# A change to a kernel

A Trainium2 kernel in Tile for eight cores. Each change is traced through the code before it is run; then its result is given, and at the end why.

## The inputs

From the reference program:

~~~python
D_MODEL = 1024
BATCH = 1
SEQ = 1024
DEPTH = 1
N_NSA_HEADS = 8
N_KV_HEADS = 2
GQA_GROUP = N_NSA_HEADS // N_KV_HEADS
HEAD_DIM = 64
NSA_WIDTH = N_NSA_HEADS * HEAD_DIM
KV_WIDTH = N_KV_HEADS * HEAD_DIM
N_BRANCHES = 3
N_GATES = N_BRANCHES * N_NSA_HEADS
CMP_BLOCK = 32
CMP_STRIDE = 16
CMP_HIDDEN = 4 * HEAD_DIM
SLC_BLOCK = 64
SLC_TOPK = 16
N_LOCAL_BLOCKS = 2
WINDOW = 512
Q_BLOCK = 128
GMLP_WIDTH = D_MODEL - NSA_WIDTH
N_GMLP_GROUPS = 8
GMLP_GROUP_DIM = GMLP_WIDTH // N_GMLP_GROUPS
GMLP_CHUNK = 128
IN_WIDTH = NSA_WIDTH + 6 * KV_WIDTH + N_GATES + 2 * GMLP_WIDTH
D_FF = ((8 * D_MODEL + 3 * 256 - 1) // (3 * 256)) * 256
N_BUCKETS = 32
REL_MAX_DISTANCE = 128
RMS_EPS = 1e-6
LN_EPS = 1e-5
kernel_name = "nsa_gmlp_parallel_hybrid"
gather_blocks = jax.vmap(jax.vmap(lambda blocks, ix: blocks[ix]))
_drawn_inputs = setup_float32
def setup_float32(seed: int = 0) -> dict:
    key = jax.random.key(0)
    ks = jax.random.split(key, 20)
    f32 = jnp.float32
    L = DEPTH
    def nrm(k, shape, scale):
        return jax.random.normal(k, shape, f32) * scale
    def gain(k, shape):
        return 1.0 + 0.05 * jax.random.normal(k, shape, f32)
    return {
        "x": nrm(ks[0], (BATCH, SEQ, D_MODEL), 1.0),
        "rel_bias": nrm(ks[1], (N_BUCKETS, N_NSA_HEADS), 0.5),
        "norm_mix_pre": gain(ks[2], (L, D_MODEL)),
        "norm_mix_post": gain(ks[3], (L, D_MODEL)),
        "norm_ffn_pre": gain(ks[4], (L, D_MODEL)),
        "norm_ffn_post": gain(ks[5], (L, D_MODEL)),
        "w_in": nrm(ks[6], (L, D_MODEL, IN_WIDTH), D_MODEL ** -0.5),
        "cmp_pos_k": nrm(ks[7], (L, CMP_BLOCK, HEAD_DIM), 0.1),
        "cmp_w1_k": nrm(ks[8], (L, CMP_BLOCK * HEAD_DIM, CMP_HIDDEN), (CMP_BLOCK * HEAD_DIM) ** -0.5),
        "cmp_w2_k": nrm(ks[9], (L, CMP_HIDDEN, HEAD_DIM), CMP_HIDDEN ** -0.5),
        "cmp_pos_v": nrm(ks[10], (L, CMP_BLOCK, HEAD_DIM), 0.1),
        "cmp_w1_v": nrm(ks[11], (L, CMP_BLOCK * HEAD_DIM, CMP_HIDDEN), (CMP_BLOCK * HEAD_DIM) ** -0.5),
        "cmp_w2_v": nrm(ks[12], (L, CMP_HIDDEN, HEAD_DIM), CMP_HIDDEN ** -0.5),
        "gmlp_ln_g": gain(ks[13], (L, GMLP_WIDTH)),
        "gmlp_ln_b": nrm(ks[14], (L, GMLP_WIDTH), 0.02),
        "gmlp_w_s": nrm(ks[15], (L, N_GMLP_GROUPS, GMLP_CHUNK, GMLP_CHUNK), GMLP_CHUNK ** -0.5),
        "gmlp_b_s": gain(ks[16], (L, N_GMLP_GROUPS, GMLP_CHUNK)),
        "w_out": nrm(ks[17], (L, D_MODEL, D_MODEL), D_MODEL ** -0.5),
        "w_gate_up": nrm(ks[18], (L, D_MODEL, 2 * D_FF), D_MODEL ** -0.5),
        "w_down": nrm(ks[19], (L, D_FF, D_MODEL), D_FF ** -0.5),
    }
def setup_float32(seed=0):
    import zlib
    import numpy as np
    out = dict(_drawn_inputs(seed))
    spreads = {}
    factors = {'cmp_pos_k': 8.0, 'gmlp_ln_b': 6.888}
    for name, (base, spread) in spreads.items():
        noise = np.random.default_rng([zlib.crc32(name.encode()), seed]).standard_normal(out[name].shape)
        drawn = base * np.exp(spread * noise) if base else spread * noise
        out[name] = jnp.asarray(drawn.astype(out[name].dtype))
    for name, factor in factors.items():
        out[name] = (out[name] * factor).astype(out[name].dtype)
    return out
def setup_inputs():
    return {k: jnp.asarray(v).astype(jnp.bfloat16) for k, v in setup_float32(0).items()}
~~~

## The kernel

This version passes the check below. Lines that stand in the diff are not repeated here, as marked.

~~~python
import math
import numpy as np
import ml_dtypes
import concourse.bass as bass
from concourse import mybir
from concourse.replica_groups import PhysicalAddress, get_dma_mask_from_physical, logical_to_physical_core_id
ACT = mybir.ActivationFunctionType
OP = mybir.AluOpType
AX = mybir.AxisListType
BF = mybir.dt.bfloat16
F32 = mybir.dt.float32
PSUM = bass.MemoryType.PSUM
DRAM = bass.MemoryType.DRAM
ALL = [list(range(8))]
NEG = -1e30
def input_shard_spec():
    return {
        "x": (None, ("core_a", "core_b", "hbm"), None),
        "rel_bias": (None, ("core_a", "core_b", "hbm")),
    }
def _bucket(d):
    n = np.maximum(d, 0)
    nf = np.maximum(n, 16).astype(np.float32)
    large = 16 + (np.log(nf / np.float32(16)) / np.float32(math.log(8.0)) * np.float32(16)).astype(np.int32)
    return np.where(n < 16, n, np.minimum(large, 31))
def _consts():
    eye = np.eye(128, dtype=np.float32)
    anti63 = np.zeros((128, 64), np.float32)
    for p in range(63):
        anti63[p, 62 - p] = 1
    oh = np.zeros((128, 128), np.float32)
    b = _bucket(np.arange(128))
    for n in range(128):
        oh[b[n], n] += 1
        oh[31, n] -= 1
    oh[32] = 1
    ohr = oh[:, ::-1]
    misc = np.concatenate([eye, eye[:, ::-1], anti63, oh, ohr], 1).astype(ml_dtypes.bfloat16)
# ... lines 39 to 45 stand in the diff
    V, S, G, T, SY = nc.vector, nc.scalar, nc.gpsimd, nc.tensor, nc.sync
    x_d = ins["x"][0]
    w_in = ins["w_in"][0]
    c_misc, c_e8 = _consts()
    misc_d = nc.inline_tensor(c_misc, "c_misc")
    e8_d = nc.inline_tensor(c_e8, "c_e8")
    with tc.sbuf_pool(name="sb", bufs=1) as P, tc.psum_pool(name="ps", bufs=2) as Q, \
            tc.tile_pool(name="dr", bufs=1, space=DRAM) as D, tc.manual_schedule():
        def sb(name, shape, dt=BF, **kw):
            return P.tile(shape, dt, name=name, **kw)
        def psA(dt=F32):
            return Q.tile([128, 1024], F32, name="psA", tag="A", bufs=2)
        def psB(shape=(128, 512), dt=F32, tag="B"):
            return Q.tile(list(shape), dt, name="ps" + tag, tag=tag, bufs=2 if tag == "B" else 1)
        def mm(o, l, r, start=True, stop=True):
            return T.matmul(o, l, r, start=start, stop=stop)
        def load(dst, src, after=None, eng=SY):
            d = eng.dma_start(dst, src)
            if after is not None:
                tc.add_manual_dep(d.ins, after.ins.name,
                                  mybir.DependencyInfo(mybir.DependencyClass.Sync, mybir.DependencyReason.DATA),
                                  reason="bulk load behind an exchange")
            return d
# ... lines 69 to 87 stand in the diff
        warm = sb("warm", [128, 128])
        V.memset(warm[:], 0.0)
        mhalf = sb("mhalf", [128, 1], F32)
        G.memset(mhalf[:], -0.5)
        tl = sb("tl", [33, 20])
        G.memset(tl[:], 0.0)
        G.memset(tl[32:33, 0:8], NEG)
        G.memset(tl[32:33, 19:20], NEG)
        edge = sb("edge", [128, 128])
        G.memset(edge[:], 0.0)
        G.affine_select(out=edge[:], in_=edge[:], pattern=[[-1, 128]], compare_op=OP.is_gt, fill=NEG, base=0,
                        channel_multiplier=1)
        def spin(n, ps):
            for _ in range(n):
                mm(ps[:, 0:512].rearrange("p (a b) -> p a b", a=4), warm[:], warm[:].unsqueeze(1).to_broadcast([128, 4, 128]))
        wps = psB(tag="F")
        spin(7, wps)
        junk = sb("junk", [128, 1024], tag="junk")
        ss = sb("ss", [128, 2], F32)
        S.activation(junk[:, 0:512], xt[:, 0:512], ACT.Square, scale=1 / 32, accum_out=ss[:, 0:1])
        V.scalar_tensor_tensor(junk[:, 512:1024], xt[:, 512:1024], 1 / 1024, xt[:, 512:1024], OP.mult, OP.mult,
                               accum_out=ss[:, 1:2])
        rs = sb("rs", [128, 1], F32)
        def rstd(dst, s2, eps=1e-6):
            V.scalar_tensor_tensor(dst, s2[:, 0:1], eps, s2[:, 1:2], OP.add, OP.add)
            G.tensor_tensor(dst, dst, mhalf[:], OP.pow)
        rstd(rs[:], ss)
        pg = psB((128, 16), BF)
        T.transpose(pg[:], gp[:], ident[0:16, 0:16])
        g8 = sb("g8", [128, 16], F32)
        V.tensor_copy(g8[:], pg[:])
        xs = sb("xs", [128, 1024], tag="xs")
        V.tensor_scalar(xs[:], xt[:], rs[:], None, OP.mult)
        spin(3, wps)
        v2 = sb("v2", [128, 8, 134], tag="v2")
        G.memset(v2[:, :, 64:65], 1.0)
        G.memset(v2[:, :, 129:134], 1.0)
# ... lines 125 to 137 stand in the diff
        transp(xT, xs, g8[:, 0:8])
        V.tensor_copy(tl[0:32, 8:9], tab[:])
        V.tensor_copy(tl[0:32, 18:19], tab[:])
        pw = psB(tag="B")
        mm(pw[0:16, 0:128], tl[:, 0:16], oh)
        mm(pw[32:36, 0:128], tl[:, 16:20], ohr)
        wfs = sb("wfs", [36, 128])
        V.tensor_copy(wfs[0:16], pw[0:16, 0:128])
        V.tensor_copy(wfs[32:36], pw[32:36, 0:128])
        wf = D.tile([16, 128], BF, name="wf")
        wr = D.tile([4, 128], BF, name="wr")
        SY.dma_start(wr[:], wfs[32:36])
        SY.dma_start(wf[:], wfs[0:16])
        hk = sb("hk", [128, 2, 128])
        SY.dma_start(hk[:, 0, :], bass.AP(wr.tensor, 256, [[1, 128], [1, 128]]))
        SY.dma_start(hk[:, 1, :], bass.AP(wr.tensor, 128, [[1, 128], [1, 128]]))
        cb = sb("cb", [63, 1024])
        SY.dma_start(cb[:], bass.AP(wf.tensor, 1, [[16, 63], [1, 1024]]))
        posr = sb("posr", [32, 128])
        load(posr[:, 0:64], ins["cmp_pos_k"][0], eng=S)
# ... lines 158 to 165 stand in the diff
        recQ = sb("recQ", [128, 2, 8, 128])
        recK = sb("recK", [128, 8, 128])
        c2 = sb("c2", [128, 2, 1040])
        rv = sb("rv", [128, 8, 134])
        lo, hi = slice(0, 64), slice(64, 128)
        V.memset(recQ[hi, 0], 0.0)
        V.memset(recQ[lo, 1], 0.0)
        spin(2, wps)
        pk = psB((128, 2, 128), tag="V")
        for t, c in enumerate((768, 1024)):
            for k in range(8):
                mm(pk[:, t, :], wA[:, k, c:c + 128], xT[:, k, :], k == 0, k == 7)
        ck = sb("ck", [128, 2, 128])
        V.tensor_copy(ck[:], pk[:])
        for t, dst in enumerate((lo, hi)):
            for g, src in enumerate((lo, hi)):
                V.tensor_copy(tk[dst, g * 4:g * 4 + 4, :], ck[src, t, :].unsqueeze(1).to_broadcast([64, 4, 128]))
        tq4 = tq[:].rearrange("p (t e) f -> p t e f", e=2)
        for t in range(2):
            pq = psA()[:, 0:256].rearrange("p (h f) -> p h f", h=2)
            for h in range(2):
                for k in range(8):
                    c = (t * 2 + h) * 128
                    mm(pq[:, h, :], wA[:, k, c:c + 128], xT[:, k, :], k == 0, k == 7)
            for e, src in enumerate((lo, hi)):
                for dst in (lo, hi):
                    o = tq4[dst, t * 2:t * 2 + 2, e, :]
                    if t:
                        S.mul(o, pq[src], 0.125)
                    else:
                        V.tensor_scalar(o, pq[src], 0.125, None, OP.mult)
        with tc.collective(replica_groups=ALL, shared_outs=[recQ[:], recK[:], c2[:], rv[:]], sems=3) as cc:
            n0 = cc.remote_dma_broadcast_einops(recK[:], tk[:], remote_sem=cc.sems[0], rearrange="R p S f -> S p R f")
            for br, rows in enumerate((lo, hi)):
                n0 += cc.remote_dma_broadcast_einops(recQ[rows, br], tq[rows], remote_sem=cc.sems[0],
                                                     rearrange="R p S f -> S p R f")
            pc = psB((128, 2, 128))
            for t, c in enumerate((512, 640)):
                for k in range(8):
                    mm(pc[:, t, :], wA[:, k, c:c + 128], xT[:, k, :], k == 0, k == 7)
            cv = sb("cv", [128, 2, 128])
# ... lines 207 to 213 stand in the diff
            for k in range(8):
                mm(pv[:, 0, 128:256], xT[:, k, :], wA[:, k, 1152:1280], k == 0, k == 7)
            for k in range(8):
                mm(pv[:, 1, 0:24], xT[:, k, :], wA[:, k, 1280:1304], k == 0, k == 7)
            gt = sb("gt", [128, 24], F32)
            S.activation(gt[:], pv[:, 1, 0:24], ACT.Tanh, scale=0.5)
            for b in range(2):
                dst = v2[:, :, b * 65:b * 65 + 64].rearrange("p (g r) d -> p g r d", g=2)
                src = pv[:, 0, b * 128:(b + 1) * 128].rearrange("p (g d) -> p g d", g=2)
                for g in range(2):
                    S.copy(dst[:, g], src[:, g, :].unsqueeze(1).to_broadcast([128, 4, 64]))
            V.tensor_scalar(v2[:, :, 130:133], gt[:].rearrange("p (h b) -> p h b", b=3), 0.5, 0.5, OP.mult, OP.add)
            n1 = 0
            for half, off in ((lo, 16), (hi, 0)):
                for kv in range(2):
                    n1 += cc.remote_dma_broadcast_einops(
# ... lines 230 to 236 stand in the diff
        w1 = {}
        w2 = {}
        for n in "kv":
            w1[n] = sb("w1" + n, [128, 16, 256], tag="w1" + n)
            src = ins["cmp_w1_" + n][0].rearrange("(b p d) h -> b d p h", b=2, p=16)
            for b in range(2):
                load(w1[n][b * 64:(b + 1) * 64], src[b], trig_c)
            w2[n] = sb("w2" + n, [128, 2, 64])
# ... lines 245 to 260 stand in the diff
        def load_gu(c, after):
            w = FW[c]
            wt = sb(f"wgu{c}", [128, 2, 8, w], tag=("wgu0", "wgu1", "wgu2", "wgu3", "wB", "w1v")[c])
            load(wt[:, 0], wgu[:, :, c * 512:c * 512 + w], after)
            load(wt[:, 1], wgu[:, :, 2816 + c * 512:2816 + c * 512 + w], after)
            wg.append(wt[:, 0])
            wu.append(wt[:, 1])
        for c in range(2):
            load_gu(c, trig_c)
        pp = psB((64, 64), BF)
        T.transpose(pp[:, 0:32], posr[:, 0:64], ident[0:32, 0:32])
# ... lines 272 to 277 stand in the diff
        def gproj_a(c):
            pu = psB(tag="F")
            for k in range(8):
                mm(pu[:], xT[:, k, :], wB[:, k, c - 1304:c - 792], k == 0, k == 7)
            xu = sb(f"xu{c}", [128, 512], tag=f"sg{int(c > 1304)}")
            sq = sb(f"xq{c}", [128, 512], F32, tag="junk" if c == 1304 else "xs")
            S.copy(xu[:], pu[:])
            S.activation(sq[:], pu[:], ACT.Square)
            G.tensor_scalar(sq[:], sq[:], 0.044715, 1.0, OP.mult, OP.add)
            G.tensor_tensor(sq[:], sq[:], xu[:], OP.mult)
            gx[c] = xu, sq
        def gproj_b(c):
            S.activation(gx[c][1][:], gx[c][1][:], ACT.Tanh, scale=math.sqrt(2 / math.pi))
        def gproj_c(c):
            xu, sq = gx[c]
            if c == 1304:
                V.scalar_tensor_tensor(zu[:], sq[:], 1.0, xu[:], OP.add, OP.mult)
                return
            V.scalar_tensor_tensor(sq[:], sq[:], 1.0, xu[:], OP.add, OP.mult)
            bst = sb("bst", [128, 6], F32)
            mv = sb("mv", [128, 2], F32)
            lr = sb("lr", [128, 1], F32)
            V.bn_stats(bst[:], sq[:])
            V.bn_aggr(mv[:], bst[:])
            G.tensor_scalar(lr[:], mv[:, 1:2], 4e-5, None, OP.add)
            G.tensor_tensor(lr[:], lr[:], mhalf[:], OP.pow)
            gx["ln"] = mv, lr
        def gproj_d():
            mv, lr = gx["ln"]
# ... lines 307 to 316 stand in the diff
                            channel_multiplier=1)
        def spatial_a2():
            pws = psB((128, 8, 128), BF, tag="F")
            for g in range(8):
                T.transpose(pws[:, g, :], wsr[:, g, :], ident)
# ... lines 322 to 336 stand in the diff
        kc = sb("kc", [64, 64])
        osw = sb("osw", [128, 8, 64], F32, tag="h1a")
        oc = sb("oc", [128, 8, 64], F32)
        oall = sb("oall", [128, 8, 64])
        LU = [[1, 0], [(0, 7)], [(1, 7)], [(0, 6)], [(1, 6)], [(0, 5)], [(1, 5)], [(0, 4)], [(1, 4)], [3], [2]]
        groups = ((0, 2), (5, 8), (2, 5))
        def count(br, i):
            return i + 1 if br == 0 else min(i, 4) + 1
        blocks = []
        for u, parts in enumerate(LU):
            for part in parts:
                for br, i in ([part] if isinstance(part, tuple) else [(0, part), (1, part)]):
                    blocks += [(u, br, i, n) for n in range(count(br, i))]
        chunks = [blocks[o:o + 4] for o in range(0, len(blocks), 4)]
        def logits_q(A, o, br, i):
            cnt = count(br, i)
            near = min(2, cnt)
            def qk(n, start, stop):
                mm(A[:, o + n * 128:o + (n + 1) * 128], recQ[:, br, i, :], recK[:, i - n, :], start, stop)
            for n in range(2, cnt):
                cut = br == 1 and n == 4
                qk(n, True, not cut)
                if cut:
                    mm(A[:, o + 512:o + 640], edge[:], ident, False, True)
            mm(A[:, o:o + near * 128], anti, hk[:, 0:near, :].rearrange("p n f -> p (n f)"), True, False)
            for n in range(near):
                qk(n, False, n == near - 1)
        def rowmaxes(u):
            A = psA()
            o = 0
            for part in LU[u]:
                if isinstance(part, tuple):
                    br, i = part
                    logits_q(A, 0, br, i)
                    V.tensor_reduce(negm[:, i, br:br + 1], A[:, 0:count(br, i) * 128], AX.X, OP.max, negate=True)
                    return
                step = 512 if part == 2 else (part + 1) * 128
                for br in range(2):
                    logits_q(A, o + br * step, br, part)
                V.tensor_reduce(negm[:, part, :],
                                A[:, o:o + 2 * step].rearrange("p (b f) -> p b f", b=2)[:, :, 0:(part + 1) * 128],
                                AX.X, OP.max, negate=True)
                o += 2 * step
        PT_ = {}
        def logits_k(c):
            t = psB()
            s = 0
            bl = chunks[c]
            while s < len(bl):
                _, br, i, _ = bl[s]
                e = s
                while e < len(bl) and bl[e][1:3] == (br, i):
                    e += 1
                m = e - s
                mm(t[:, s * 128:e * 128].rearrange("p (n f) -> p n f", n=m), negm[:, i, br:br + 1].to_broadcast([128, 128]),
                   ident.unsqueeze(1).to_broadcast([128, m, 128]), True, False)
                for k in range(s, e):
                    n = bl[k][3]
                    r = t[:, k * 128:(k + 1) * 128]
                    if n < 2:
                        mm(r, hk[:, n, :], anti, False, False)
                    if br == 1 and n == 4:
                        mm(r, ident, edge[:], False, False)
                    mm(r, recK[:, i - n, :], recQ[:, br, i, :], False, k == e - 1)
                s = e
            PT_[c] = sb("PT", [128, 4, 128], tag="PT", bufs=4)
            w = len(bl)
            S.activation(PT_[c][:, 0:w, :], t[:, 0:w * 128].rearrange("p (n f) -> p n f", n=w), ACT.Exp)
        av = {}
        def values(c):
# ... lines 407 to 418 stand in the diff
                    V.tensor_tensor(den[:, 0:m], den[:, 0:m], rv[:, g0:g1, 131:133], OP.mult)
                    ob = sb("ob", [128, 3, 2, 64], F32, tag="ob", bufs=2)
                    V.tensor_tensor(ob[:, 0:m], a[:, 0:m, :, 0:64],
                                    den[:, 0:m].unsqueeze(3).to_broadcast([128, m, 2, 64]), OP.mult)
# ... lines 423 to 429 stand in the diff
            V.tensor_copy(c2[hi, :, 1024:1040], pos[:, :, 16:32])
        def comp_b(kv):
            if kv == 0:
                cx["hp"] = psB((128, 4, 64), tag="F")
            n = "kv"[kv]
            blk = c2[:, kv, 16:1040].rearrange("p (c f) -> p c f", f=16)
            for t in range(2):
                for p in range(16):
                    mm(cx["hp"][:, kv * 2 + t, :], w1[n][:, p, t * 128:(t + 1) * 128], blk[:, :, p], p == 0, p == 15)
        def comp_c():
            hp = cx["hp"]
            hb = sb("hb", [128, 4, 63], F32, tag="junk")
            bias = sb("hbias", [128, 4], F32)
            V.tensor_copy(bias[:], hp[:, :, 63])
            V.tensor_tensor(hb[:], hp[:, :, 0:63], bias[:].unsqueeze(2).to_broadcast([128, 4, 63]), OP.add)
            sq = sb("sq", [128, 4, 63], F32, tag="zn")
            G.tensor_tensor(sq[:], hb[:], hb[:], OP.mult)
            G.tensor_scalar(sq[:], sq[:], 0.044715, 1.0, OP.mult, OP.add)
            G.tensor_tensor(sq[:], sq[:], hb[:], OP.mult)
            cx["hb"], cx["sq"] = hb, sq
        def comp_d():
            S.activation(cx["sq"][:], cx["sq"][:], ACT.Tanh, scale=math.sqrt(2 / math.pi))
            cx["hg"] = sb("hg", [128, 4, 63])
            V.scalar_tensor_tensor(cx["hg"][:], cx["sq"][:], 1.0, cx["hb"][:], OP.add, OP.mult)
        def comp_e():
            hg = cx["hg"]
            pc = psB((64, 2, 64), tag="F")
            for t in range(2):
                mm(pc[:, 0, 0:63], w2["k"][:, t, :], hg[:, t, :], t == 0, t == 1)
            for t in range(2):
                mm(pc[0:63, 1, :], hg[:, 2 + t, :], w2["v"][:, t, :], t == 0, t == 1)
            V.tensor_scalar(kc[:, 0:63], pc[:, 0, 0:63], 0.5, None, OP.mult)
            V.tensor_scalar(vc[:, 0:64], pc[0:63, 1, :], 0.5, None, OP.mult)
        def cb_a():
            Ac = psB((128, 8, 64), tag="F")
            for i in range(8):
                mm(Ac[:, i, 0:63], recQ[lo, 0, i, :], kc[:, 0:63], True, False)
                mm(Ac[:, i, 0:63], cb[:, i * 128:(i + 1) * 128], anti63, False, True)
            V.tensor_reduce(negc[:], Ac[:, :, 0:63], AX.X, OP.max, negate=True)
            V.memset(negc[0:31, 0:1], 0.0)
        def cb_b():
            At = psA()
            cx["PTc"] = sb("PTc", [63, 8, 128], tag="t2")
            for h in range(2):
                cols = slice(h * 512, h * 512 + 512)
                mm(At[0:63, cols].rearrange("p (n f) -> p n f", n=4), kc[:, 0:63], recQ[lo, 0, h * 4:h * 4 + 4, :], True, False)
                mm(At[0:63, cols], anti63, cb[:, cols], False, False)
            for i in range(8):
                mm(At[0:63, i * 128:(i + 1) * 128], negc[:, i:i + 1].to_broadcast([128, 63]), ident, False, i % 4 == 3)
            S.activation(cx["PTc"][:].rearrange("p n f -> p (n f)"), At[0:63, :], ACT.Exp)
        def cb_c():
            a = psA().rearrange("p (g f) -> p g f", g=2)[:, :, 0:260].rearrange("p g (n d) -> p g n d", n=4)
            for i in range(8):
                mm(a[:, i // 4, i % 4, :], cx["PTc"][:, i, :], vc[:])
            den = sb("denc", [128, 2, 4], F32)
            V.tensor_scalar(den[:], a[:, :, :, 64], 1e-30, None, OP.max)
            V.reciprocal(den[:], den[:])
            V.tensor_tensor(den[:], den[:], rv[:, :, 130].rearrange("p (g n) -> p g n", g=2), OP.mult)
            V.tensor_tensor(oc[:].rearrange("p (g n) d -> p g n d", g=2), a[:, :, :, 0:64],
                            den[:].unsqueeze(3).to_broadcast([128, 2, 4, 64]), OP.mult)
# ... lines 490 to 501 stand in the diff
                    done += 1
                logits_k(c)
            if c >= 2:
# ... lines 505 to 516 stand in the diff
        def oproj(ks, last):
# ... lines 518 to 552 stand in the diff
                mm(wps2[:, 0:512], warm[:], t[:])
        spin(6, wps2)
# ... lines 555 to 577 stand in the diff
            nt = 4 if c < 5 else 2
            w = nt * 128
            pg_, pu_ = psB(), psB(tag="VF"[c % 2])
            for ps_, ww in ((pg_, wg[c]), (pu_, wu[c])):
                for t in range(nt):
                    for k in range(8):
                        mm(ps_[:, t * 128:(t + 1) * 128], ww[:, k, t * 128:(t + 1) * 128], hT[:, k, :], k == 0, k == 7)
            sg = sb("sg", [128, 512], tag=f"sg{c % 2}")
            S.activation(sg[:, 0:w], pg_[:, 0:w], ACT.Silu)
            V.tensor_tensor(aTs[c // 2][:, c % 2 * 4:c % 2 * 4 + nt, :].rearrange("p t f -> p (t f)"), sg[:, 0:w], pu_[:, 0:w], OP.mult)
# ... lines 588 to 595 stand in the diff
            for arm in tc.SwitchCoreId([mybir.EngineType.Pool, mybir.EngineType.SP], n=128):
                rank = arm.logical % 8
                phys = [logical_to_physical_core_id(arm.logical - rank + q, arm.node_id_4) for q in range(8)]
                if rank:
                    root = PhysicalAddress.from_phys(phys[0], node_id=arm.node_id_4)
                    for h in range(2):
                        cc.remote_dma(ya[:, rank, H[h]], yo[h][:], remote_sem=cc.sems[h], pid=root.pnc,
                                      routing_id=root.rid,
                                      dma_engine_mask=get_dma_mask_from_physical(phys[rank], phys[0]))
                else:
                    cc.wait_entry_barrier(synchronizes=[ya[:]])
                    total = sum(get_dma_mask_from_physical(p, phys[0]).bit_count() for p in phys[1:])
                    for h in range(2):
                        cc.wait_inc(cc.sems[h], total, acquire=[ya[:, :, H[h]]])
                    for h in range(2):
                        SY.dma_start(o3[:, 0, H[h]], yo[h][:])
                    for h in range(2):
                        SY.dma_start(o3[:, 1:8, H[h]], ya[:, 1:8, H[h]])
~~~

## The check

Each version is built for the chip and then run in the instruction-level simulator with its race detector on. The run must end, and the outputs must be finite and agree with the reference within bounds. A version can fail by a data race, a semaphore race, a deadlock, NaN or inf, wrong values, a read of memory that it has not written, or a refusal by the build. The simulator fills memory that was never written with NaN and refuses most reads of bytes that still belong to an earlier tile. Tile gives a tile its slot at its first write; tiles of one tag take their slots in the order in which the code first writes them, while other ready work may be reordered; a deadlock over slots is found when the kernel is built.

## Change 1, to the kernel above

~~~diff
--- before.py
+++ after.py
@@ -39,7 +39,10 @@
     e8 = np.zeros((8, 512), np.float32)
     for g in range(8):
         e8[g, g * 64:(g + 1) * 64] = 1
-    return misc, e8.astype(ml_dtypes.bfloat16)
+    sel = np.zeros((8, 384), np.float32)
+    for g in range(3):
+        sel[g, g * 128:(g + 1) * 128] = 1
+    return misc, np.concatenate([e8, sel], 1).astype(ml_dtypes.bfloat16)
 def kernel(tc, ins, outs):
     nc = tc.nc
     out = outs[0]
@@ -69,19 +72,20 @@
         xt = sb("xt", [128, 1024])
         load(xt[:], x_d)
         misc = sb("misc", [128, 576])
-        load(misc[:], misc_d[:], eng=S)
-        nc.scalar.preload_act_table(ACT.Exp)
+        load(misc[:, 0:128], misc_d[:, 0:128], eng=S)
         ident, anti, anti63 = misc[:, 0:128], misc[:, 128:256], misc[0:63, 256:319]
         oh, ohr = misc[0:33, 320:448], misc[0:33, 448:576]
         tab = sb("tab", [32, 1])
         gp = sb("gp", [16, 128])
-        load(gp[0:8, :], ins["norm_mix_pre"][0].rearrange("(k p) -> k p", p=128))
-        load(gp[8:16, :], ins["norm_ffn_pre"][0].rearrange("(k p) -> k p", p=128))
+        load(gp[0:8, :], ins["norm_mix_pre"][0].rearrange("(k p) -> k p", p=128), eng=S)
+        load(gp[8:16, :], ins["norm_ffn_pre"][0].rearrange("(k p) -> k p", p=128), eng=S)
+        nc.scalar.preload_act_table(ACT.Exp)
         load(tab[:], ins["rel_bias"][:, :], eng=S)
         wA = sb("wA", [128, 8, 1304], tag="wA")
         wB = sb("wB", [128, 8, 1024], tag="wB")
         w_in3 = w_in.rearrange("(k p) c -> p k c", p=128)
         load(wA[:, :, 768:1152], w_in3[:, :, 768:1152])
+        load(misc[:, 128:576], misc_d[:, 128:576])
         load(wA[:, :, 0:512], w_in3[:, :, 0:512])
         load(wA[:, :, 512:768], w_in3[:, :, 512:768])
         load(wA[:, :, 1152:1304], w_in3[:, :, 1152:1304])
@@ -125,13 +129,14 @@
         vc = sb("vc", [63, 65])
         G.memset(vc[:, 64:65], 1.0)
         xT = sb("xT", [128, 8, 128], tag="xT")
-        def transp(dst, src, gains):
+        def transp(dst, src, gains, both=False):
             for h in range(2):
                 pt = psB((128, 4, 128), BF, tag="BV"[h])
                 for k in range(4):
                     T.transpose(pt[:, k, :], src[:, (h * 4 + k) * 128:(h * 4 + k + 1) * 128], ident)
-                if h == 0:
-                    V.tensor_tensor(dst[:, 0:4], pt[:], gains[:, 0:4].unsqueeze(2).to_broadcast([128, 4, 128]), OP.mult)
+                if h == 0 or both:
+                    hs_ = slice(h * 4, h * 4 + 4)
+                    V.tensor_tensor(dst[:, hs_], pt[:], gains[:, hs_].unsqueeze(2).to_broadcast([128, 4, 128]), OP.mult)
                 else:
                     for k in range(4):
                         S.mul(dst[:, 4 + k, :], pt[:, k, :], gains[:, 4 + k:5 + k])
@@ -158,8 +163,13 @@
         load(posr[:, 64:128], ins["cmp_pos_v"][0], eng=S)
         bs = sb("bs", [8, 128])
         load(bs[:], ins["gmlp_b_s"][0], eng=S)
-        e8 = sb("e8", [8, 512])
+        e8 = sb("e8", [8, 896])
         load(e8[:], e8_d[:], eng=S)
+        grow = sb("grow", [3, 1024], tag="wgu1")
+        load(grow[0:1], ins["norm_mix_post"][0:1, :], eng=S)
+        load(grow[1:2], ins["norm_ffn_post"][0:1, :], eng=S)
+        load(grow[2:3, 0:512], ins["gmlp_ln_g"][0:1, :], eng=S)
+        load(grow[2:3, 512:1024], ins["gmlp_ln_b"][0:1, :], eng=S)
         tq = sb("tq", [128, 8, 128], tag="h1a")
         tk = sb("tk", [128, 8, 128], tag="h1b")
         t2 = sb("t2", [128, 2, 8, 128], tag="t2")
@@ -207,7 +217,7 @@
             V.tensor_copy(cv[:], pc[:])
             for dst in (lo, hi):
                 for g, src in enumerate((lo, hi)):
-                    V.tensor_copy(t2[dst, :, g * 4:g * 4 + 4, :], cv[src].unsqueeze(2).to_broadcast([64, 2, 4, 128]))
+                    trig_c = V.tensor_copy(t2[dst, :, g * 4:g * 4 + 4, :], cv[src].unsqueeze(2).to_broadcast([64, 2, 4, 128]))
             pv = psB((128, 2, 256), tag="F")
             for k in range(8):
                 mm(pv[:, 0, 0:128], xT[:, k, :], wA[:, k, 896:1024], k == 0, k == 7)
@@ -230,7 +240,6 @@
                         c2[half, kv, off:off + 1024].rearrange("p (r f) -> p r f", r=8), t2[half, kv],
                         remote_sem=cc.sems[1], rearrange="R p S f -> S p R f")
             n2 = cc.remote_dma_broadcast_einops(rv[:], v2[:], remote_sem=cc.sems[2], rearrange="R p S f -> S p R f")
-            trig_c = cc.last_trigger
             cc.wait_inc(cc.sems[0], n0, acquire=[recQ[:], recK[:]])
             cc.wait_inc(cc.sems[1], n1, acquire=[c2[:]])
             cc.wait_inc(cc.sems[2], n2, acquire=[rv[:]])
@@ -245,16 +254,10 @@
             load(w2[n][:], ins["cmp_w2_" + n][0].rearrange("(t p) d -> p t d", p=128), trig_c)
         load(wB[:, :, 512:1024], w_in3[:, :, 1816:2328], trig_c)
         load(wB[:, :, 0:512], w_in3[:, :, 1304:1816], trig_c)
-        lng = sb("lng", [128, 2, 512], tag="lng")
-        load(lng[:, 0, :], ins["gmlp_ln_g"][0:1, :].partition_broadcast(128), trig_c)
-        load(lng[:, 1, :], ins["gmlp_ln_b"][0:1, :].partition_broadcast(128), trig_c)
         wsr = sb("wsr", [128, 8, 128], tag="wsr")
         load(wsr[:], ins["gmlp_w_s"][0].rearrange("g t s -> t g s"), trig_c)
         wo = sb("wo", [128, 8, 1024], tag="wo")
         load(wo[:], ins["w_out"][0].rearrange("(k p) c -> p k c", p=128), trig_c)
-        gpost = sb("gpost", [128, 2, 1024])
-        load(gpost[:, 0, :], ins["norm_mix_post"][0:1, :].partition_broadcast(128), trig_c)
-        load(gpost[:, 1, :], ins["norm_ffn_post"][0:1, :].partition_broadcast(128), trig_c)
         wgu = ins["w_gate_up"][0].rearrange("(k p) c -> p k c", p=128)
         FW = [512] * 5 + [256]
         wg, wu = [], []
@@ -272,6 +275,17 @@
         T.transpose(pp[:, 32:64], posr[:, 64:128], ident[0:32, 0:32])
         pos = sb("pos", [64, 2, 32])
         V.tensor_copy(pos[:], pp[:].rearrange("p (k f) -> p k f", k=2))
+        gpost = [sb(f"gpost{n}", [128, 1024]) for n in range(2)]
+        lng = [sb(f"lng{n}", [128, 512]) for n in range(2)]
+        for n in range(2):
+            pr = psA()
+            for h in range(2):
+                mm(pr[:, h * 512:h * 512 + 512], e8[0:3, 512 + n * 128:640 + n * 128], grow[:, h * 512:h * 512 + 512])
+            (S.copy if n == 0 else V.tensor_copy)(gpost[n][:], pr[:])
+        for n in range(2):
+            pr = psB(tag="VF"[n])
+            mm(pr[:], e8[0:3, 768:896], grow[:, n * 512:n * 512 + 512])
+            S.copy(lng[n][:], pr[:])
         zu = sb("zu", [128, 512], tag="ob1")
         zv = sb("zv", [128, 512], tag="ob0")
         gx = {}
@@ -307,10 +321,11 @@
             sq = gx[1816][1]
             zn = sb("zn", [128, 512], tag="zn")
             V.tensor_scalar(zn[:], sq[:], mv[:, 0:1], lr[:], OP.subtract, OP.mult)
-            G.tensor_tensor(zn[:], zn[:], lng[:, 0, :], OP.mult)
-            G.tensor_tensor(zv[:], zn[:], lng[:, 1, :], OP.add)
+            G.tensor_tensor(zn[:], zn[:], lng[0][:], OP.mult)
+            G.tensor_tensor(zv[:], zn[:], lng[1][:], OP.add)
         wsT = sb("wsT", [128, 8, 128])
-        mixed = sb("mixed", [128, 1024], tag="h1b")
+        mixA = sb("mixA", [128, 512], tag="h1b")
+        mixG = sb("mixG", [128, 512])
         mT = sb("mT", [128, 8, 128])
         def spatial_a():
             G.affine_select(out=wsr[:], in_=wsr[:], pattern=[[0, 8], [-1, 128]], compare_op=OP.is_ge, fill=0.0, base=0,
@@ -322,15 +337,15 @@
             S.copy(wsT[:], pws[:])
         def spatial_b():
             psv = psB(tag="F")
-            mm(psv[:], bs[:], e8[:], True, False)
+            mm(psv[:], bs[:], e8[:, 0:512], True, False)
             for g in range(8):
                 sl = slice(g * 64, (g + 1) * 64)
                 mm(psv[:, sl], wsT[:, g, :], zv[:, sl], False, g == 7)
-            V.scalar_tensor_tensor(mixed[:, 512:1024], psv[:], 0.5, zu[:], OP.mult, OP.mult)
+            V.scalar_tensor_tensor(mixG[:], psv[:], 0.5, zu[:], OP.mult, OP.mult)
         def spatial_c():
             pm = psB((128, 4, 128), BF, tag="F")
             for k in range(4):
-                T.transpose(pm[:, k, :], mixed[:, 512 + k * 128:512 + (k + 1) * 128], ident)
+                T.transpose(pm[:, k, :], mixG[:, k * 128:(k + 1) * 128], ident)
             S.copy(mT[:, 4:8, :], pm[:])
         negm = sb("negm", [128, 8, 2])
         negc = sb("negc", [128, 8])
@@ -407,12 +422,15 @@
             for k, (_, br, i, n) in enumerate(chunks[c]):
                 g0, g1 = next(g for g in groups if g[0] <= i < g[1])
                 if g0 not in av:
-                    av[g0] = psB((128, 3, 2, 65), tag="V")
+                    av[g0] = psB((128, 3, 2, 65), tag="F" if g0 == 0 else "V")
                 cnt = count(br, i)
                 mm(av[g0][:, i - g0, br, :], PT_[c][:, k, :], rv[:, i - n, br * 65:br * 65 + 65], n == 0, n == cnt - 1)
                 if n == cnt - 1 and br == 1 and i == {0: 0, 5: 5, 2: 2}[g0]:
                     m = g1 - g0
                     a = av[g0]
+                    if g0 == 5:
+                        a = sb("avs", [128, 3, 2, 65], F32, tag="junk")
+                        S.copy(a[:], av[g0][:])
                     den = sb("den", [128, 3, 2], F32, tag="den", bufs=2)
                     V.tensor_scalar(den[:, 0:m], a[:, 0:m, :, 64], 1e-30, None, OP.max)
                     V.reciprocal(den[:, 0:m], den[:, 0:m])
@@ -423,7 +441,7 @@
                     eng = V if g0 == 2 else G
                     eng.tensor_tensor(osw[:, g0:g1, :], ob[:, 0:m, 0, :], ob[:, 0:m, 1, :], OP.add)
                     if g0 == 2:
-                        V.tensor_tensor(oall[:, g0:g1, :], osw[:, g0:g1, :], oc[:, g0:g1, :], OP.add)
+                        cx["o"] = V.tensor_tensor(oall[:, g0:g1, :], osw[:, g0:g1, :], oc[:, g0:g1, :], OP.add)
         cx = {}
         def comp_a():
             V.tensor_copy(c2[lo, :, 1024:1040], pos[:, :, 0:16])
@@ -490,12 +508,14 @@
         def cb_d():
             G.tensor_tensor(oall[:, 5:8, :], osw[:, 5:8, :], oc[:, 5:8, :], OP.add)
             G.tensor_tensor(oall[:, 0:2, :], osw[:, 0:2, :], oc[:, 0:2, :], OP.add)
-        fill = {3: [comp_a], 5: [lambda: comp_b(0)], 6: [lambda: comp_b(1), comp_c], 7: [comp_d],
-                8: [lambda: gproj_a(1816)], 9: [spatial_a, comp_e, lambda: gproj_b(1816)], 10: [cb_a, lambda: gproj_c(1816)],
-                11: [cb_b, gproj_d, lambda: gproj_a(1304)], 12: [spatial_a2], 13: [lambda: gproj_b(1304), cb_c, cb_d],
-                14: [lambda: gproj_c(1304)], 16: [spatial_b], 18: [spatial_c]}
+        fill = {3: [comp_a], 4: [lambda: comp_b(0)], 5: [lambda: comp_b(1), comp_c], 6: [comp_d],
+                7: [lambda: gproj_a(1816), spatial_a], 8: [comp_e, lambda: gproj_b(1816)],
+                9: [lambda: gproj_c(1816), lambda: gproj_a(1304)], 10: [cb_a, gproj_d],
+                11: [cb_b, lambda: gproj_b(1304)], 12: [spatial_a2, lambda: gproj_c(1304)], 13: [cb_c, cb_d],
+                15: [spatial_b], 17: [spatial_c]}
         done = 0
-        for c in range(len(chunks) + 2):
+        def step(c):
+            nonlocal done
             if c < len(chunks):
                 while done < min(len(LU), chunks[c][-1][0] + 2):
                     rowmaxes(done)
@@ -505,12 +525,16 @@
                 values(c - 2)
             for f in fill.get(c, ()):
                 f()
-        mx3 = mixed[:, 0:512].rearrange("p (r d) -> p r d", r=8)
-        with tc.collective(replica_groups=ALL, shared_outs=[mixed[:]], sems=1) as cc:
+        for c in range(14):
+            step(c)
+        with tc.collective(replica_groups=ALL, shared_outs=[mixA[:]], sems=1) as cc:
+            for c in range(14, len(chunks) + 2):
+                step(c)
             (s0,) = cc.sems
-            n0 = cc.remote_dma_broadcast_einops(mx3, oall[:], remote_sem=s0, rearrange="R p S f -> S p R f")
-            trig_o = cc.last_trigger
-            cc.wait_inc(s0, n0, acquire=[mixed[:, 0:512]])
+            n0 = cc.remote_dma_broadcast_einops(mixA[:].rearrange("p (r d) -> p r d", r=8), oall[:], remote_sem=s0,
+                                                rearrange="R p S f -> S p R f")
+            trig_o = cx["o"]
+            cc.wait_inc(s0, n0, acquire=[mixA[:]])
         for c in range(2, 6):
             load_gu(c, trig_o)
         po = [psA(), psA()]
@@ -518,35 +542,41 @@
             for n in range(2):
                 for k in ks:
                     mm(po[n][:, 0:512], mT[:, k, :], wo[:, k, n * 512:(n + 1) * 512], k == 4, last and k == ks[-1])
+        nc.scalar.preload_act_table(ACT.Sqrt)
         oproj((4, 5, 6, 7), False)
         wps = psB(tag="V")
         spin(4, wps)
         pm = psB((128, 4, 128), BF, tag="F")
         for k in range(4):
-            T.transpose(pm[:, k, :], mixed[:, k * 128:(k + 1) * 128], ident)
+            T.transpose(pm[:, k, :], mixA[:, k * 128:(k + 1) * 128], ident)
         S.copy(mT[:, 0:4, :], pm[:])
         oproj((0, 1, 2, 3), True)
         junk = sb("junk2", [128, 1024], tag="junk")
         H = (slice(0, 512), slice(512, 1024))
+        eps = sb("eps", [128, 1], F32)
+        V.memset(eps[:], 1e-6)
         def sumsq(src, dst, h):
             S.activation(junk[:, H[h]], src, ACT.Square, scale=1 / 32, accum_out=dst[:, h:h + 1])
+        def rstd2(dst, s2, bias):
+            S.activation(dst, s2[:, 1:2], ACT.Sqrt, bias=bias)
+            V.reciprocal(dst, dst)
         def postnorm(ps, gain, resid, dst, name, between):
             ssn = sb("ss" + name, [128, 2], F32)
-            sumsq(ps[0][:, 0:512], ssn, 0)
-            sumsq(ps[1][:, 0:512], ssn, 1)
+            b0 = sb("b0" + name, [128, 1], F32)
+            tmp = [sb(f"tmp{name}{h}", [128, 512], tag=("t2", "zn")[h]) for h in range(2)]
+            for h in range(2):
+                sumsq(ps[h][:, 0:512], ssn, h)
+                V.tensor_tensor(tmp[h][:], ps[h][:, 0:512], gain[:, H[h]], OP.mult)
+                if h == 0:
+                    V.tensor_tensor(b0[:], ssn[:, 0:1], eps[:], OP.add)
             rn = sb("rs" + name, [128, 1], F32)
-            rstd(rn[:], ssn)
-            tmp = [sb(f"tmp{name}{h}", [128, 512], tag=("t2", "zn")[h]) for h in range(2)]
-            S.mul(tmp[1][:], ps[1][:, 0:512], rn[:])
-            V.scalar_tensor_tensor(tmp[0][:], ps[0][:, 0:512], rn[:], gain[:, H[0]], OP.mult, OP.mult)
-            V.tensor_tensor(dst[0][:], tmp[0][:], resid[0], OP.add)
-            between(0)
-            V.tensor_tensor(tmp[1][:], tmp[1][:], gain[:, H[1]], OP.mult)
-            V.tensor_tensor(dst[1][:], tmp[1][:], resid[1], OP.add)
-            between(1)
+            rstd2(rn[:], ssn, b0[:])
+            for h in range(2):
+                V.scalar_tensor_tensor(dst[h][:], tmp[h][:], rn[:], resid[h], OP.mult, OP.add)
+                between(h)
         h1 = [sb("h1_0", [128, 512], tag="h1a"), sb("h1_1", [128, 512], tag="ob1")]
         ss3 = sb("ss3", [128, 2], F32)
-        postnorm(po, gpost[:, 0, :], [xt[:, h] for h in H], h1, "2", lambda h: sumsq(h1[h][:], ss3, h))
+        postnorm(po, gpost[0], [xt[:, h] for h in H], h1, "2", lambda h: sumsq(h1[h][:], ss3, h))
         wps2 = psB(tag="B")
         def spin_on(t, n):
             for _ in range(n):
@@ -555,23 +585,26 @@
         spin_on(h1[0], 3)
         spin_on(h1[1], 4)
         rs3 = sb("rs3", [128, 1], F32)
-        rstd(rs3[:], ss3)
+        b03 = sb("b03", [128, 1], F32)
+        V.tensor_tensor(b03[:], ss3[:, 0:1], eps[:], OP.add)
+        rstd2(rs3[:], ss3, b03[:])
         nc.scalar.preload_act_table(ACT.Silu)
         hs = sb("hs", [128, 1024], tag="xs")
         for h in range(2):
             V.tensor_scalar(hs[:, H[h]], h1[h][:], rs3[:], None, OP.mult)
         hT = sb("hT", [128, 8, 128], tag="xT")
-        transp(hT, hs, g8[:, 8:16])
+        transp(hT, hs, g8[:, 8:16], True)
         spin(2, wps2)
         wdt = [sb("wd0", [128, 10, 1024], tag="wA"), sb("wd1", [128, 4, 1024], tag="w1k"),
                sb("wd2", [128, 8, 1024], tag="wo")]
         def wd(t):
             return wdt[0][:, t] if t < 10 else wdt[1][:, t - 10] if t < 14 else wdt[2][:, t - 14]
-        for t0, t1_ in ((0, 4), (4, 10), (10, 14), (14, 18), (18, 22)):
-            n = 0 if t0 < 10 else 1 if t0 < 14 else 2
-            o = (0, 10, 14)[n]
-            load(wdt[n][:, t0 - o:t1_ - o],
-                 ins["w_down"][0, t0 * 128:t1_ * 128, :].rearrange("(t p) d -> p t d", p=128), trig_o)
+        for h in range(2):
+            for t0, t1_ in ((0, 10), (10, 14), (14, 22)):
+                n = 0 if t0 < 10 else 1 if t0 < 14 else 2
+                o = (0, 10, 14)[n]
+                load(wdt[n][:, t0 - o:t1_ - o, H[h]],
+                     ins["w_down"][0, t0 * 128:t1_ * 128, H[h]].rearrange("(t p) d -> p t d", p=128), trig_o)
         aTs = [sb(f"aT{n}", [128, 8, 128], tag="aT", bufs=3) for n in range(3)]
         pd = [psA(), psA()]
         for c in range(6):
@@ -588,8 +621,9 @@
         for n in range(2):
             for t in range(22):
                 mm(pd[n][:, 0:512], aTs[t // 8][:, t % 8, :], wd(t)[:, n * 512:(n + 1) * 512], t == 0, t == 21)
+        nc.scalar.preload_act_table(ACT.Sqrt)
         yo = [sb("yo0", [128, 512], tag="ob0"), sb("yo1", [128, 512], tag="xs")]
-        postnorm(pd, gpost[:, 1, :], [t[:] for t in h1], yo, "4", lambda h: None)
+        postnorm(pd, gpost[1], [t[:] for t in h1], yo, "4", lambda h: None)
         ya = sb("ya", [128, 8, 1024], tag="wgu0")
         with tc.collective(replica_groups=ALL, shared_outs=[ya[:]], sems=2) as cc:
             o3 = out[0].rearrange("(r p) f -> p r f", p=128)
~~~

### Trace

1. The diff in order.
   - `e8` grows to [8, 896] with a `sel` block.
   - `misc` loads in two parts, and the gains move to the ACT queue.
   - `transp` gains `both`.
   - `grow` [3, 1024] takes tag `wgu1`.
   - `trig_c` becomes a Vector copy.
   - `lng` and `gpost` are built by matmul through psA and tags V, F.
   - `mixed` splits into `mixA` (tag `h1b`) and `mixG`.
   - `av[0]` moves to PSUM tag F, and `avs` takes tag `junk`.
   - `fill` is renumbered, and steps 14 on run inside the second collective.
   - `trig_o` becomes `cx["o"]`.
   - The post norms use Sqrt plus reciprocal.
   - `w_down` loads in column halves.

2. Constants: `np.concatenate([e8, sel], 1)` gives 512 + 384 = 896 columns. `e8[0:3, 512 + n*128:640 + n*128]` has ones only in row n, so the product against `grow` puts row n on all 128 partitions. For `lng`, 768:896 selects row 2, whose halves are the LN gain and bias. Rows 0 and 1 are written whole, and row 2 as 0:512 and 512:1024. No unwritten byte enters the contraction. Each matmul is 512 fp32, one bank.

3. `misc`: `ident` is columns 0:128, loaded first; `anti`, `anti63`, `oh` and `ohr` lie in 128:576, loaded on SY. Both ranges are written before their first readers in the code, and Tile places the waits.

4. `grow` and `wgu1`: does `load_gu(1, trig_c)` deadlock? It precedes in the code the matmuls that read `grow`. The load waits for `grow`'s release by those PE matmuls. They need `e8` and `grow` from ACT-queue loads, and psA, V and F slots whose earlier users are finished by other engines. Nothing they need is queued on SY behind `load_gu(1)`, so the wait ends.

5. `trig_c` and `trig_o` only delay bulk loads. The last `t2` copy exists before the first use of `trig_c`. `cx["o"]` is set when block (br 1, i 2, n 2) finishes. Block counts by unit are 6, 8, 5, 7, 5, 6, 5, 5, 5, 8, 6, totalling 66, so there are 17 chunks. The last is chunk 16, with `values(16)` at step 18, and `range(14, 19)` includes 18. The key is therefore set before `trig_o = cx["o"]`.

6. PSUM tag F, one buffer. `av[0]` covers blocks 0 to 5, chunks 0 and 1, hence steps 2 and 3, and is read at step 3. `hp` is written at steps 4 and 5 and read by `comp_c` at 5. Then come `pu` at 7, `pc` at 8, `pu` at 9, `Ac` at 10, `pws` at 12, `psv` at 15 and `pm` at 17. Each is read by its own function before the next first write. Tag V: `av[5]` starts in chunk 1 and ends at block 41, in chunk 10. `av[2]` starts at block 42, in the same chunk, after `S.copy(a[:], av[g0][:])`, and waits for that copy. The total stays 4 + 2 + 1 + 1 = 8 banks.

7. Tag `junk`, one slot: users are the first `junk`, `hb` at 5, `xq1304` at 9, `avs`, then `junk2`. `hb` is last read by `comp_d` at 6. `avs` is written in `values(10)`, at step 12. Its predecessor `xq1304` is last read by `lambda: gproj_c(1304)` in `fill[12]`, after `values` in the same step. Does this close a cycle? The ACT copy waits for `V.scalar_tensor_tensor(zu[:], sq[:], ...)`; the Vector `den` operations need `avs` and stand earlier in the code. If Vector kept strict code order, it would stop.

8. The data edges of that place: `gproj_c(1304)` needs `xu`, the Tanh from `fill[11]`, and slot `ob1`, which has no earlier user. None depends on `avs`, `den` or `av[2]`. By the stated slot rule only first writes within one tag hold code order, and other ready work may move ahead. The `zu` operation is ready while `den` is not, so it can go first, release the slot and let `avs` proceed. The dependency graph has no cycle. What `tc.manual_schedule()` does to Vector order is not printed, so a risk remains.

9. The rest of `fill`: `comp_a` 3 precedes `comp_b` 4. `comp_e` 8 precedes `cb_a` 10. `gproj_c(1816)` 9 precedes `gproj_d` 10, which precedes `spatial_b` 15. `zu` is written at 12. `comp_d`'s tile in `zn` is finished at 6, before `zn` is rewritten at 10. `wsT` is ready at 12. Every producer precedes its consumer.

10. Second collective: `mixA` is written only by the broadcast and read by transposes after `cc.wait_inc(s0, n0, acquire=[mixA[:]])`. Its slot held `tk`, whose sends ended in the first collective. `oall` columns 0:2 and 5:8 are written at step 13 and 2:5 at 18, all before the send. `mixG` holds only local gMLP columns, so the local write no longer shares the exchanged tile.

11. Norms: `b0 = ss0 + eps`, then `Sqrt(ss1 + b0)`, then the Vector reciprocal: the same rstd as before. The Trainium skill's ScalarE page advises this pair over Rsqrt. `tmp = ps * gain` is rounded to bf16, then multiplied by `rn` and added to the residual; the relative error is no larger than with the old rounding. The sums use two distinct `accum_out` columns. The ACT and Vector reads of one bank are serialized by Tile. Names `b02`, `b03`, `b04` differ.

12. `w_down`: 0:10, 10:14 and 14:22 for each column half cover all 22 tiles. Tags `wA`, `w1k` and `wo` have had their last readers by then.

13. Space, per partition in bytes.
    - Weights: wA 20864, wB 16384, wgu0 to wgu3 65536, w1k and w1v 16384, wo 16384; together 135552.
    - Exchange: recQ 4096, recK 2048, c2 4160, rv 2144, v2 2144, t2 4096, h1a and h1b 4096; together 22784, running 158336.
    - xt, junk, xs, xT, cb, wsr, wsT, mT and oc at 2048 each, 18432; gpost 4096, lng 2048, ob0 and ob1 2048, sg 2048, PT 4096, ob 3072, aT 6144; together 41984, running 200320.
    - zn, mixG and oall 3072; e8 1792; misc 1152; hk 512; ck and cv 1024; w2 512; hg 512; warm, edge, wfs, posr, bs and gp 1536; pos and kc 256; vc 160; together 10528, running 210848.
    - Small tiles come to about 1000, giving about 211850.

    The skill's SBUF page puts the usable size near 208 KiB, which is 212992. It fits by about 1 KiB.

14. Weighing: values, coverage and banks close. The riskiest access is the first write of `avs` into `junk` ahead of `gproj_c(1304)` in code order. It is closed by the rule that other ready work may be scheduled ahead, the `zu` operation depending on nothing behind it. Deadlock there is the chief alternative, and a space refusal is second. The forecast is a pass.

Verdict before the run: it passes the check (chance of passing: 59 in 100).

### Result

The version deadlocked.

~~~text
concourse.bass_interp.DeadlockException: Deadlock detected!
Tile psV_873 (needed by I-874, InstMatmult from kernel.py::64) is waiting for a slot of tag 'V' of pool 'ps' (bufs=1); all of that tag's slots are held by psV_513.
Tile avs_864 (needed by I-865, InstTensorCopy from kernel.py::433) is waiting for a slot of tag 'junk' of pool 'sb' (bufs=1); all of that tag's slots are held by xq1304_757.
If the tiles on a line above must be live at the same time, raise bufs= for their tag or give some of them another tag.
Core 0, ins I-867, InstTensorScalarPtr from kernel.py::435 deadlocked waiting for instruction I-865, InstTensorCopy from kernel.py::433 to complete in instruction I-867
Core 0, ins I-868, InstReciprocal from kernel.py::436 deadlocked waiting for instruction I-867, InstTensorScalarPtr from kernel.py::435 to complete in instruction I-868
Core 0, ins I-869, InstTensorTensor from kernel.py::437 deadlocked waiting for instruction I-868, InstReciprocal from kernel.py::436 to complete in instruction I-869
Core 0, ins I-871, InstTensorTensor from kernel.py::439 deadlocked waiting for instruction I-869, InstTensorTensor from kernel.py::437 to complete in instruction I-871
Core 0, ins I-871, InstTensorTensor from kernel.py::439 deadlocked waiting for instruction I-865, InstTensorCopy from kernel.py::433 to complete in instruction I-871
Core 0, ins I-872, InstTensorTensor from kernel.py::442 deadlocked waiting for instruction I-871, InstTensorTensor from kernel.py::439 to complete in instruction I-872
Core 0, ins I-875, InstMatmult from kernel.py::64 deadlocked waiting for instruction I-874, InstMatmult from kernel.py::64 to start in instruction I-875
Core 0, ins I-877, InstMatmult from kernel.py::336 deadlocked waiting for instruction I-875, InstMatmult from kernel.py::64 to start in instruction I-877
Core 0, ins I-878, InstMatmult from kernel.py::336 deadlocked waiting for instruction I-877, InstMatmult from kernel.py::336 to start in instruction I-878
[cut]
~~~

## Trying a fix

Step 7 found this cycle; step 8 wrongly dismissed it. I-865 is the `avs` copy, and xq1304_757 holds `junk`. I-867, a `den` operation, waits for I-865 ahead of the `zu` operation that frees that slot. psV_873 (`av[2]`) waits behind the copy, since psV_513 is `av[5]`.

~~~diff
--- before.py
+++ after.py
@@ -512,5 +512,5 @@
                 7: [lambda: gproj_a(1816), spatial_a], 8: [comp_e, lambda: gproj_b(1816)],
                 9: [lambda: gproj_c(1816), lambda: gproj_a(1304)], 10: [cb_a, gproj_d],
-                11: [cb_b, lambda: gproj_b(1304)], 12: [spatial_a2, lambda: gproj_c(1304)], 13: [cb_c, cb_d],
+                11: [cb_b, lambda: gproj_b(1304), lambda: gproj_c(1304)], 12: [spatial_a2], 13: [cb_c, cb_d],
                 15: [spatial_b], 17: [spatial_c]}
         done = 0
~~~

The last read of `xq1304` now stands in step 11, after its Tanh and before `values(10)` in step 12, so `junk` is free without any later Vector work. `zu` needs only the step 9 tiles and slot `ob1`. No bytes are added. What remains is a fault in the unreached tail: the second collective or the new norms. A pass is likelier than not. Chance of passing: 82 in 100.

The patched version passed the check.

The pass confirms that moving the last read of `xq1304` into step 11 frees `junk` before `values(10)`, and that nothing hidden behind the cycle fails the check, though the patched version was not run on a chip. The patch cures the fault. It gives up the step of slack between the Tanh and the `zu` operation on Vector. Giving `avs` the tag `wgu2`, first written after `trig_o`, would also serve, but was not tried.

## Why change 1 failed

The rule that decides the case is that an engine's instructions keep code order under `tc.manual_schedule()`, which the kernel prints where its pools open. A slot wait is then a wait on every instruction that stands on the reader's engine before the last reader of the old tile. Before the change, `den` read `av` in PSUM directly, so no tile took `junk` between `xq1304` and `junk2`.

On a chip. The build stops while the instructions are being ordered, so no program exists and nothing reaches a chip.

The trace in hindsight. Step 7 reached the right cycle; step 8 dismissed it. It assumed that "The `zu` operation is ready while `den` is not, so it can go first", applying the general reordering statement to a kernel that opens `tc.manual_schedule()`, a line that it kept only as a residual risk. Vector order read from the code, `values(c - 2)` before `f()` in `step(c)`, would have settled a deadlock.

Step 14 repeated the mistake by calling that reordering a closing rule. Step 6 said that `av[2]` waits for the copy, but did not follow the wait to PE and the transposes of `spatial_a2` behind it. Its placing of `av[2]` at block 42 and the count of 66 blocks in step 5 recount correctly, and the patched version also built, so the space refusal that step 14 ranked second did not come.

To carry over. When a new tile joins a single-slot tag under `tc.manual_schedule()`, find the last reader of the tile that holds the slot, and check that it is not issued after an instruction on its own engine that waits, directly or through other instructions, for the new tile.
